# A change to a kernel

A Trainium2 kernel in raw Bass. Each change is traced through the code before it is run; then its result is given, and at the end why.

## The inputs

From the reference program:

~~~python
D_MODEL = 2048
BATCH = 1
SEQ = 256
DEPTH = 2
CHUNK = 64
N_MIXERS = 2
N_ATTN_LAYERS = (DEPTH + 1) // 2
N_GLA_LAYERS = DEPTH // 2
DIFF_HEAD_DIM = 128
DIFF_HEADS = D_MODEL // (2 * DIFF_HEAD_DIM)
Q_BLOCK = 128
GLA_HEADS = 4
GLA_KEY_DIM = D_MODEL // 2
GLA_VAL_DIM = D_MODEL
GLA_DK = GLA_KEY_DIM // GLA_HEADS
GLA_DV = GLA_VAL_DIM // GLA_HEADS
GLA_GATE_RANK = 16
GLA_GATE_TAU = 16.0
D_FF = 4 * D_MODEL
DN_ALPHA = (2.0 * DEPTH) ** 0.25
DN_BETA = (8.0 * DEPTH) ** -0.25
LN_EPS = 1e-5
RMS_EPS = 1e-6
kernel_name = "hybrid_diffattn_gla_deepnorm_encoder"
_drawn_inputs = setup_inputs
def setup_inputs(seed: int = 0) -> dict:
    key = jax.random.key(seed)
    ks = jax.random.split(key, 20)
    D = D_MODEL
    NA, NG = N_ATTN_LAYERS, N_GLA_LAYERS
    def nrm(k, shape, scale):
        return jax.random.normal(k, shape, jnp.float32) * scale
    x = nrm(ks[0], (BATCH, SEQ, D), 1.0)
    qk_cols = 4 * DIFF_HEADS * DIFF_HEAD_DIM
    v_cols = 2 * DIFF_HEADS * DIFF_HEAD_DIM
    attn_w_qkv = jnp.concatenate(
        [nrm(ks[1], (NA, D, qk_cols), D ** -0.5),
         nrm(ks[2], (NA, D, v_cols), D ** -0.5 * DN_BETA)], axis=-1)
    attn_w_o = nrm(ks[3], (NA, v_cols, D), v_cols ** -0.5 * DN_BETA)
    attn_lambda = nrm(ks[4], (NA, 4, DIFF_HEAD_DIM), 0.1)
    attn_subln = 1.0 + nrm(ks[5], (NA, 2 * DIFF_HEAD_DIM), 0.01)
    gla_w_in = jnp.concatenate(
        [nrm(ks[6], (NG, D, 2 * GLA_KEY_DIM), D ** -0.5),
         nrm(ks[7], (NG, D, GLA_VAL_DIM), D ** -0.5 * DN_BETA),
         nrm(ks[8], (NG, D, GLA_VAL_DIM), D ** -0.5),
         nrm(ks[9], (NG, D, GLA_GATE_RANK), D ** -0.5)], axis=-1)
    gla_w_gk2 = nrm(ks[10], (NG, GLA_GATE_RANK, GLA_KEY_DIM), GLA_GATE_RANK ** -0.5)
    gla_b_gk = nrm(ks[11], (NG, GLA_KEY_DIM), 0.01)
    gla_norm = 1.0 + nrm(ks[12], (NG, GLA_DV), 0.01)
    gla_w_o = nrm(ks[13], (NG, GLA_VAL_DIM, D), GLA_VAL_DIM ** -0.5 * DN_BETA)
    mlp_w1 = nrm(ks[14], (DEPTH, D, D_FF), D ** -0.5 * DN_BETA)
    mlp_w2 = nrm(ks[15], (DEPTH, D_FF, D), D_FF ** -0.5 * DN_BETA)
    ln_g = 1.0 + nrm(ks[16], (DEPTH, 2, D), 0.01)
    ln_b = nrm(ks[17], (DEPTH, 2, D), 0.01)
    return {"x": x,
            "attn_w_qkv": attn_w_qkv, "attn_w_o": attn_w_o,
            "attn_lambda": attn_lambda, "attn_subln": attn_subln,
            "gla_w_in": gla_w_in, "gla_w_gk2": gla_w_gk2, "gla_b_gk": gla_b_gk,
            "gla_norm": gla_norm, "gla_w_o": gla_w_o,
            "mlp_w1": mlp_w1, "mlp_w2": mlp_w2,
            "ln_g": ln_g, "ln_b": ln_b}
def setup_inputs(seed=0):
    import zlib
    import numpy as np
    out = dict(_drawn_inputs(seed))
    spreads = {}
    factors = {'attn_subln': 8.0, 'gla_b_gk': 8.0, 'gla_norm': 8.0, 'ln_g': 2.692, 'ln_b': 2.732}
    for name, (base, spread) in spreads.items():
        noise = np.random.default_rng([zlib.crc32(name.encode()), seed]).standard_normal(out[name].shape)
        drawn = base * np.exp(spread * noise) if base else spread * noise
        out[name] = __import__('jax').numpy.asarray(drawn.astype(out[name].dtype))
    for name, factor in factors.items():
        out[name] = (out[name] * factor).astype(out[name].dtype)
    return out
~~~

## The kernel

This version passes the check below. Parts that the changes do not touch are left out, as marked.

~~~python
import math
from contextlib import ExitStack
import concourse.bass as bass
from concourse import mybir
F32 = mybir.dt.float32
F32R = mybir.dt.float32r
ALU = mybir.AluOpType
ACT = mybir.ActivationFunctionType
P = 128
D = 2048
SEQ = 256
TB = SEQ // P
KT = D // P
COLS = 512
TILES = 4
KPT = KT // TILES
QUARTERS = D // COLS
DEPTH = 2
FF = 4 * D
CHUNKS = FF // D
CHUNK = 64
HEADS = 8
DH = 128
PAIRS = HEADS // 2
# ... lines 25 to 34 left out
GLA_Q_SCALE = DK ** -0.5
ALPHA = (2.0 * DEPTH) ** 0.25
LN_EPS = 1e-5
RMS_EPS = 1e-6
G_WO = 3 * PAIRS
G_MLP = [G_WO + QUARTERS, 0]
G_GLA = G_MLP[0] + 8 * CHUNKS
G_VR = G_GLA + 4
G_GWO = G_VR + 2 * GLA_HEADS
G_MLP[1] = G_GWO + QUARTERS
COLS_MLP = [2 * PAIRS, 2 * PAIRS + 4 * CHUNKS + 4]
COLS_GLA = 2 * PAIRS + 4 * CHUNKS
RES_MLP = [QUARTERS, 2 * QUARTERS + 4 * CHUNKS]
RES_GWO = QUARTERS + 4 * CHUNKS
ROWS_WO = PAIRS
ROWS_MLP = [ROWS_WO + QUARTERS, 0]
ROWS_VR = ROWS_MLP[0] + 4 * CHUNKS
ROWS_GWO = ROWS_VR + 2 * GLA_HEADS
ROWS_MLP[1] = ROWS_GWO + QUARTERS
LN_BANKS = (5, 6, 7)
def build(nc, x, attn_w_qkv, attn_w_o, attn_lambda, attn_subln, gla_w_in, gla_w_gk2, gla_b_gk,
          gla_norm, gla_w_o, mlp_w1, mlp_w2, ln_g, ln_b, out):
    ctx = ExitStack()
    with ctx:
# ... lines 59 to 62 left out
        raw = sb("raw", [P, TILES, KPT, COLS])
        hi = sb("hi", [P, TILES, KPT, COLS], F32R)
        lo = sb("lo", [P, TILES, KPT, COLS], F32R)
        X = sb("X", [P, KT, 2, SEQ], F32R)
        res = sb("res", [P, TB, D])
        f_bytes = KT * 2 * SEQ * 4
        f_at = nc.sbuf_base
        F_hold = sb("F_hold", [P, f_bytes // 4])
        F = nc.alloc_sbuf_tensor_at("F", [P, KT, 2, SEQ], F32R, offset=f_at)
        G = nc.alloc_sbuf_tensor_at("G", [P, GLA_HEADS, DKT, 4, SEQ], F32, offset=f_at)
        G_QD, G_KI, G_D, G_R = range(4)
        wz_hi = sb("wz_hi", [P, KT, RANK], F32R)
        wz_lo = sb("wz_lo", [P, KT, RANK], F32R)
# ... lines 76 to 78 left out
        ln_stats = sb("ln_stats", [P, TB, QUARTERS, 6])
# ... lines 80 to 91 left out
        chunk_decay = sb("chunk_decay", [P, GLA_HEADS * DKT, 2])
        def part(at, *dims):
            n = math.prod(dims)
            v = work[:, at:at + n]
            if len(dims) == 1:
                return v
            names = "abc"[:len(dims)]
            return v.rearrange(f"p ({' '.join(names)}) -> p {' '.join(names)}",
                               **{k: d for k, d in zip(names, dims)})
# ... lines 101 to 106 stand in the diff
        probs = part(3072, 2, 384)
        mixed = part(3840, 384)
        mixedT = part(4224, 2, 384)
        o_norm = part(4992, 2, 2, SEQ)
        mask = part(6016, 384)
        subln = part(6400, 256)
        qk_half = part(6656, 2, SEQ)
        lam_rows = part(4992, 4, DH)
        wz_raw = part(2048, KT, RANK)
        cum = part(0, GLA_HEADS * DKT, SEQ)
        gate = part(2048, GLA_HEADS * DKT, SEQ)
        gk_tmp = part(4096, GLA_HEADS * DKT, SEQ)
        to_last = part(4096, GLA_HEADS * DKT, 3, CHUNK)
        zT = part(4096, SEQ)
        w_gk2 = part(4352, KEY)
        z_half = part(5376, SEQ)
        scan_mask = part(6144, SEQ)
        gla_half = part(2048, 2, 2, SEQ)
        gla_qk = part(3072, 2, 2, SEQ)
        keys = part(0, DKT, 4, SEQ)
        gla_v = part(2048, TB, DV)
        silu_r = part(3072, TB, DV)
        sig = part(4096, DV)
        pairT = part(4608, 384)
        gla_o = part(4992, TB, DV)
        gla_gain = part(6016, DV)
        ps = ctx.enter_context(nc.psum_tensor("ps", [P, 8, COLS], F32))
        x_loaded = [sem(f"x_loaded{q}") for q in range(QUARTERS)]
        raw_full = [sem(f"raw_full{j}") for j in range(TILES)]
# ... lines 136 to 142 left out
        lo_ready = sem("lo_ready")
        w_used = sem("w_used")
        first_block_done = sem("first_block_done")
        half_copied = sem("half_copied")
        halves_added = sem("halves_added")
# ... lines 148 to 155 left out
        res_scaled = sem("res_scaled")
        squared = sem("squared")
        f_hi = sem("f_hi")
        f_lo = sem("f_lo")
# ... lines 160 to 217 left out
        def blk(t):
            return slice(t * P, (t + 1) * P)
        def place(L, i):
            return (i % TB, i // TB) if L == 0 else (i // QUARTERS, i % QUARTERS)
        block = ctx.enter_context(nc.Block())
        @block.sync
        def _(sp):
            def load_group(g, w, col, row=0):
                for j in range(TILES):
                    sp.wait_ge(lo_ready, 4 * g + j - 3)
                    sp.dma_start(raw[:, j], w[:, bass.ds(row + KPT * j, KPT), bass.ds(col, COLS)]
                                 ).then_inc(raw_full[j], 16)
            for q in range(QUARTERS):
# ... lines 231 to 233 left out
                sp.dma_start(raw[:, q], w_qkv[:, KPT * q:KPT * (q + 1), 0:COLS]).then_inc(raw_full[q], 16)
# ... lines 235 to 262 left out
            sp.wait_ge(out_stored, 16 * TB * QUARTERS)
        @block.gpsimd
        def _(pool):
# ... lines 266 to 268 left out
            def scale_residual(L):
                for i in range(TB * QUARTERS):
# ... lines 271 to 273 left out
                    pool.tensor_scalar(r, r, ALPHA, None, ALU.mult).then_inc(res_scaled, 1)
# ... lines 275 to 354 left out
        def _(pe):
            def mm(o, w, m, start, stop):
                return pe.matmul(o, w, m, start=start, stop=stop)
            def rows_pass(g, t, acts, after=None):
                acc = ps[:, 4 * t, :]
                for j in range(TILES):
                    if t == 0:
                        pe.wait_ge(lo_ready, 4 * g + j + 1)
                    for k in range(KPT):
                        a = 4 * j + k
                        first, last = a == 0, a == KT - 1
# ... lines 366 to 368 left out
                    if t == 1:
                        m.then_inc(w_used, 1)
# ... lines 371 to 374 left out
            def rows_late(g, acts, ready, bank_free, after=None):
                for t, tiles in ((0, (0, 1, 2)), (1, (0, 1, 2)), (0, (3,)), (1, (3,))):
                    for j in tiles:
                        if j == 0:
                            pe.wait_ge(*bank_free[t])
                        if t == 0:
                            pe.wait_ge(lo_ready, 4 * g + j + 1)
                            pe.wait_ge(*ready(j))
                        acc = ps[:, 4 * t, :]
# ... lines 384 to 388 left out
                        if t == 1:
                            m.then_inc(w_used, 1)
# ... lines 391 to 394 left out
            def cols_group(g, par, acts, after=None):
                for j in range(TILES):
                    pe.wait_ge(lo_ready, 4 * g + j + 1)
                    for k in range(KPT):
                        a = 4 * j + k
                        first, last = a == 0, a == KT - 1
                        for i in range(4):
                            acc = ps[:, 4 * par + i, :]
                            if first:
                                mm(acc, hi[:, j, k, blk(i)], acts[:, a, :, :], True, False)
                            m = mm(acc[:, 0:SEQ], lo[:, j, k, blk(i)], acts[:, a, 0, :], False, False)
                            if not first:
                                m = mm(acc, hi[:, j, k, blk(i)], acts[:, a, :, :], False, last)
                        if k == KPT - 1:
                            m.then_inc(w_used, 1)
                        if after and (j, k) in after:
                            after[j, k]()
            def turn_quarter(L, i):
# ... lines 413 to 419 left out
                for b in range(QUARTERS):
                    m = pe.transpose(ps[:, LN_BANKS[i % 3], blk(b)], res[:, t, blk(4 * q + b)], ident[:, :])
                m.then_inc(ln_turned, 1)
            def cols_by_block(g, L, after=None):
                turn = {(0, 1, 3): 4, (0, 3, 0): 5, (1, 0, 1): 6, (1, 1, 1): 7}
                for t in range(TB):
                    for j in range(TILES):
                        if t == 0:
                            pe.wait_ge(hi_ready, 4 * g + j + 1)
                        else:
                            pe.wait_ge(lo_ready, 4 * g + j + 1)
                        pe.wait_ge(x_lo, 8 * L + QUARTERS * t + j + 1)
                        for k in range(KPT):
                            a = 4 * j + k
                            for i in range(4):
                                acc = ps[:, i, :].rearrange("p (s t) -> p s t", s=2)
                                m = mm(acc[:, :, blk(t)], hi[:, j, k, blk(i)], X[:, a, :, blk(t)], t == 0 and a == 0, False)
                                if t:
                                    m = mm(acc[:, 0, :], lo[:, j, k, blk(i)], X[:, a, 0, :], False, a == KT - 1)
                            if t == 1 and k == KPT - 1:
                                m.then_inc(w_used, 1)
# ... lines 441 to 444 left out
            def first_group():
                turn = {(0, 0): 2, (0, 1): 3, (1, 0): 4, (1, 1): 5, (2, 0): 6, (2, 1): 7}
                for j in range(TILES):
                    pe.wait_ge(hi_ready, j + 1)
                    pe.wait_ge(x_lo, 2 * j + 2)
                    for k in range(KPT):
                        a = 4 * j + k
                        for i in range(4):
                            mm(ps[:, i, :], hi[:, j, k, blk(i)], X[:, a, :, :], a == 0, False)
                        if (j, k) in turn:
                            turn_quarter(0, turn[j, k])
                    pe.wait_ge(lo_ready, j + 1)
                    for k in range(KPT):
                        a = 4 * j + k
                        for i in range(4):
                            m = mm(ps[:, i, 0:SEQ], lo[:, j, k, blk(i)], X[:, a, 0, :], False, a == KT - 1)
                    m.then_inc(w_used, 1)
# ... lines 462 to 464 left out
            def scores(n, hp, c):
                pe.wait_ge(halves_added, 4 * c + 4)
                if hp:
                    pe.wait_ge(maxes, 4 * n)
                for s in range(2):
                    i = 2 * hp + s
                    mm(ps[:, 1 + s, 0:P], qT[:, i, blk(0)], kT[:, i, blk(0)], True, True)
                    m = mm(ps[:, 1 + s, P:P + SEQ], qT[:, i, blk(1)], kT[:, i, :], True, True)
                m.then_inc(scores_done, 1)
            def turn_mixed(n, hp):
                pe.wait_ge(mixed_ready, n + 1)
                for b in range(3):
                    m = pe.transpose(ps[:, 3 + 4 * hp, blk(b)], mixed[:, blk(b)], ident[:, :])
                m.then_inc(mixed_turned, 1)
            def weigh_values(n, hp, c):
# ... lines 480 to 482 left out
                mm(o[:, 0:SEQ], mixedT[:, hp, blk(0)], v_rows[:, 0, col], True, True)
                mm(o[:, SEQ:], mixedT[:, hp, blk(1)], v_rows[:, 0, col], True, False)
                mm(o[:, SEQ:], mixedT[:, hp, blk(2)], v_rows[:, 1, col], False, True).then_inc(pv_done, 1)
            def turn_output(n, hp):
# ... lines 487 to 490 left out
                for e in range(2):
                    for t in range(TB):
                        m = pe.transpose(bank[:, e * SEQ + t * P:e * SEQ + (t + 1) * P],
                                         o_norm[:, hp, t, blk(e)], ident[:, :])
                m.then_inc(o_turned, 1)
            def v_group(g, c):
                pe.wait_ge(halves_added, 4 * c + 2)
                rows_pass(g, 0, X, {(0, 1): lambda: scores(2 * c, 0, c)})
                pe.wait_ge(halves_added, 4 * c + 4)
                rows_pass(g, 1, X, {(1, 0): lambda: scores(2 * c + 1, 1, c), (1, 1): lambda: turn_mixed(2 * c, 0)})
            first_group()
            pe.wait_ge(x_lo, 8)
            cols_group(1, 1, X)
            with pe.Fori(0, PAIRS - 1) as c:
# ... lines 505 to 508 left out
                cols_group(3 * c + 3, 0, X, {
# ... lines 510 to 514 left out
                cols_group(3 * c + 4, 1, X)
            c = PAIRS - 1
            v_group(3 * c + 2, c)
            rows_late(G_WO, F, lambda j: (o_lo, 2 * j + 2), ((v_copied, 2 * c + 1), (v_copied, 2 * c + 2)), {
# ... lines 519 to 521 left out
            def out_groups(g0, r0, n, acts):
                with pe.Fori(0, n) as q:
                    pe.wait_ge(res_added, 2 * q + (2 * r0 - 1))
                    rows_pass(q + g0, 0, acts)
                    pe.wait_ge(res_added, 2 * q + 2 * r0)
                    rows_pass(q + g0, 1, acts)
# ... lines 528 to 533 left out
                    return
                rows_pass(g, 1, acts, {(1, 1): lambda: (turn_quarter(L, 0), turn_quarter(L, 1)),
                                       (1, 2): lambda: turn_quarter(L, 2), (1, 3): lambda: turn_quarter(L, 3)})
            out_groups(G_WO + 1, 1, QUARTERS - 2, F)
            last_out_group(G_WO + 3, 3, F, 1)
            def up_pair(m, L, g, n, r, first):
                pe.wait_ge(res_added, 2 * r - 1)
                pe.wait_ge(halves_added, 2 * n - 2)
                if first:
# ... lines 543 to 552 stand in the diff
            def mlp(m, L):
                g0, n0, r0 = G_MLP[m], COLS_MLP[m], RES_MLP[m]
                up_pair(m, L, g0, n0, r0, True)
                up_pair(m, L, g0 + 2, n0 + 2, r0, False)
                down_first(m, 0, g0 + 4, n0 + 4, r0)
                out_groups(g0 + 5, r0 + 1, 3, F)
                with pe.Fori(1, CHUNKS - 1) as ch:
                    with pe.Fori(0, 2) as p:
                        up_pair(m, L, 8 * ch + 2 * p + g0, 4 * ch + 2 * p + n0, 4 * ch + r0, False)
                    down_first(m, ch, 8 * ch + (g0 + 4), 4 * ch + (n0 + 4), 4 * ch + r0)
                    with pe.Fori(0, 3) as q:
                        pe.wait_ge(res_added, 8 * ch + 2 * q + (2 * r0 + 1))
                        rows_pass(8 * ch + q + (g0 + 5), 0, F)
                        pe.wait_ge(res_added, 8 * ch + 2 * q + (2 * r0 + 2))
                        rows_pass(8 * ch + q + (g0 + 5), 1, F)
                ch = CHUNKS - 1
                with pe.Fori(0, 2) as p:
                    up_pair(m, L, 2 * p + (g0 + 8 * ch), 2 * p + (n0 + 4 * ch), r0 + 4 * ch, False)
                down_first(m, ch, g0 + 8 * ch + 4, n0 + 4 * ch + 4, r0 + 4 * ch)
                out_groups(g0 + 8 * ch + 5, r0 + 4 * ch + 1, 2, F)
                last_out_group(g0 + 8 * ch + 7, r0 + 4 * ch + 3, F, L + 1)
            mlp(0, 1)
            def gate_inputs():
# ... lines 576 to 578 left out
                for a in range(KT):
                    if a == 0:
                        mm(z, wz_hi[:, a, :], X[:, a, :, :], True, False)
                    m = mm(z[:, 0:SEQ], wz_lo[:, a, :], X[:, a, 0, :], False, False)
                    if a:
                        m = mm(z, wz_hi[:, a, :], X[:, a, :, :], False, a == KT - 1)
                m.then_inc(z_done, 1)
            def gate_scores():
                pe.wait_ge(zT_ready, 1)
                pe.wait_ge(gk2_loaded, 16)
                for i in range(KEY // P):
                    m = mm(ps[:, 4 + i // 2, (i % 2) * SEQ:(i % 2 + 1) * SEQ], w_gk2[0:RANK, blk(i)],
# ... lines 591 to 595 left out
            cols_group(G_GLA + 1, 1, X)
            pe.wait_ge(halves_added, 2 * COLS_GLA + 2)
            cols_group(G_GLA + 2, 0, X)
            pe.wait_ge(halves_added, 2 * COLS_GLA + 4)
            cols_group(G_GLA + 3, 1, X)
            def key_pairs(h):
                pe.wait_ge(keys_staged, h + 1)
                plan = [(0, 0, G_KI, 0), (1, 0, G_D, 0), (2, 0, G_R, 0), (2, 1, G_KI, P), (3, 0, G_R, P), (3, 1, G_D, P)]
                for chunk, sblk, kind, at in plan:
                    col = chunk * CHUNK if sblk == 0 else SEQ + (chunk - 2) * CHUNK
                    for e in range(DKT):
                        m = mm(ps[:, 1, col:col + CHUNK], keys[:, e, kind, at:at + P],
                               keys[:, e, G_QD, chunk * CHUNK:(chunk + 1) * CHUNK], e == 0, e == DKT - 1)
                m.then_inc(pairs_done, 1)
            def weigh_gla(h):
                pe.wait_ge(pairs_masked, h + 1)
                pe.wait_ge(v_copied, 2 * h + (2 * PAIRS + 2))
                mm(ps[:, 2, :], pairT[:, 0:P], gla_v[:, 0, :], True, True)
                mm(ps[:, 3, :], pairT[:, P:2 * P], gla_v[:, 0, :], True, False)
                mm(ps[:, 3, :], pairT[:, 2 * P:3 * P], gla_v[:, 1, :], False, True).then_inc(go_done, 1)
            def turn_gla(h, t):
                pe.wait_ge(go_normed, 2 * h + t + 1)
                for e in range(DV // P):
                    m = pe.transpose(ps[:, 5 + t, blk(e)], gla_o[:, t, blk(e)], ident[:, :])
                m.then_inc(go_turned, 1)
            def r_group(h):
                pe.wait_ge(v_copied, 2 * h + (2 * PAIRS + 1))
                rows_pass(2 * h + (G_VR + 1), 0, X, {(0, 0): lambda: key_pairs(h), (0, 3): lambda: weigh_gla(h)})
                pe.wait_ge(v_copied, 2 * h + (2 * PAIRS + 2))
                rows_pass(2 * h + (G_VR + 1), 1, X)
            pe.wait_ge(halves_added, 2 * COLS_GLA + 6)
            rows_pass(G_VR, 0, X)
            pe.wait_ge(halves_added, 2 * COLS_GLA + 8)
            rows_pass(G_VR, 1, X)
            with pe.Fori(0, GLA_HEADS - 1) as h:
                r_group(h)
                pe.wait_ge(r_gated, 2 * h + 1)
                rows_pass(2 * h + (G_VR + 2), 0, X, {(0, 3): lambda: turn_gla(h, 0)})
                pe.wait_ge(r_gated, 2 * h + 2)
                rows_pass(2 * h + (G_VR + 2), 1, X, {(1, 0): lambda: turn_gla(h, 1)})
            h = GLA_HEADS - 1
            r_group(h)
            rows_late(G_GWO, F, lambda j: (go_lo, 2 * j + 2), ((r_gated, 2 * h + 1), (r_gated, 2 * h + 2)), {
                (0, 2): lambda: turn_gla(h, 0), (1, 0): lambda: turn_gla(h, 1)})
            out_groups(G_GWO + 1, RES_GWO + 1, QUARTERS - 2, F)
            last_out_group(G_GWO + 3, RES_GWO + 3, F, 3)
            mlp(1, 3)
        @block.scalar
        def _(act):
            def split_hi(g, j):
                act.wait_ge(raw_full[j], 16 * g + 16)
                if not isinstance(g, int) or g:
                    act.wait_ge(w_used, 4 * g + j - 3)
                act.activation(hi[:, j], raw[:, j], ACT.Copy).then_inc(hi_ready, 1)
            def split_some(g, n):
                for j in range(n):
                    split_hi(g, j)
            def split_all(g):
                split_some(g, TILES)
            def copy_halves(g, n, par, dst, slots=2, scale=1.0):
                act.wait_ge(w_used, 4 * g + 4)
                for s in range(2):
                    if slots == 1:
                        if s or not isinstance(n, int) or n:
                            act.wait_ge(halves_added, 2 * n + s)
                    elif not isinstance(n, int) or n:
                        act.wait_ge(halves_added, 2 * n + s - 1)
                    b = 4 * par + 2 * s
                    d = dst if slots == 1 else dst[:, s]
                    act.activation(d, ps[:, b:b + 2, SEQ:], ACT.Copy, scale=scale).then_inc(half_copied, 1)
            def x_hi_quarter(L, i):
                t, q = place(L, i)
                act.wait_ge(ln_turned, 8 * L + i + 1)
                act.activation(X[:, 4 * q:4 * q + 4, 0, blk(t)],
                               ps[:, LN_BANKS[i % 3], :].rearrange("p (b t) -> p b t", t=P),
                               ACT.Copy).then_inc(x_hi, 1)
            for i in range(TB * QUARTERS):
                x_hi_quarter(0, i)
                if i % 2:
                    split_hi(0, i // 2)
# ... lines 676 to 682 left out
            def copy_mixedT(n, hp):
                act.wait_ge(mixed_turned, n + 1)
                act.activation(mixedT[:, hp, :], ps[:, 3 + 4 * hp, 0:384], ACT.Copy).then_inc(mixedT_ready, 1)
            def squares(n, hp):
                act.wait_ge(pv_done, n + 1)
                for t in range(TB):
                    act.activation(o_norm[:, hp, t, :], ps[:, 5 + hp, t * SEQ:(t + 1) * SEQ], ACT.Square,
                                   accum_out=sq_sum[:, hp, t:t + 1]).then_inc(sq_done, 1)
            def o_hi_head(n, hp):
                act.wait_ge(o_turned, n + 1)
                act.activation(F[:, bass.ds(2 * n, 2), 0, :],
                               ps[:, 7 - 2 * hp, :].rearrange("p (e t) -> p e t", e=2), ACT.Copy).then_inc(o_hi, 1)
            def copy_v(k, bank_done, dst):
                act.wait_ge(*bank_done)
                act.activation(dst, ps[:, 4 * k, :], ACT.Copy).then_inc(v_copied, 1)
            def v_window(g, c):
                exps(2 * c, 0)
                copy_v(0, (first_block_done, c + 1), v_rows[:, 0, :])
                split_hi(g + 1, 0)
                exps(2 * c + 1, 1)
                copy_mixedT(2 * c, 0)
                split_hi(g + 1, 1)
                copy_v(1, (w_used, 4 * g + 4), v_rows[:, 1, :])
                split_hi(g + 1, 2)
                split_hi(g + 1, 3)
            split_some(1, 3)
            copy_halves(0, 0, 0, qk_half, 1, Q_SCALE)
            act.wait_ge(small_loaded, 64)
            act.activation(wz_hi[:, :, :], wz_raw, ACT.Copy).then_inc(wz_hi_ready, 1)
            act.wait_ge(lam_dots, 2)
            act.activation(lam_parts[:, 2:4], lam_parts[:, 0:2], ACT.Exp).then_inc(lam_exps, 1)
            split_hi(1, 3)
            split_some(2, 3)
            copy_halves(1, 1, 1, qk_half, 1)
            split_hi(2, 3)
            with act.Fori(0, PAIRS - 1) as c:
                v_window(3 * c + 2, c)
                g = 3 * c + 3
                split_hi(g + 1, 0)
                copy_mixedT(2 * c + 1, 1)
                squares(2 * c, 0)
                split_hi(g + 1, 1)
                squares(2 * c + 1, 1)
                split_hi(g + 1, 2)
                o_hi_head(2 * c, 0)
                o_hi_head(2 * c + 1, 1)
                copy_halves(g, 2 * c + 2, 0, qk_half, 1, Q_SCALE)
                split_hi(g + 1, 3)
                split_some(g + 2, 3)
                copy_halves(g + 1, 2 * c + 3, 1, qk_half, 1)
                split_hi(g + 2, 3)
            c = PAIRS - 1
# ... lines 735 to 739 left out
            split_hi(G_WO + 1, 0)
            o_hi_head(2 * c + 1, 1)
            for j in range(1, TILES):
                split_hi(G_WO + 1, j)
            with act.Fori(0, 2) as q:
                split_all(q + (G_WO + 2))
            def ln_window(g, L):
                if L == 4:
                    return
                split_hi(g + 1, 0)
                split_hi(g + 1, 1)
                x_hi_quarter(L, 0)
                x_hi_quarter(L, 1)
                split_hi(g + 1, 2)
                x_hi_quarter(L, 2)
                x_hi_quarter(L, 3)
                split_hi(g + 1, 3)
# ... lines 757 to 783 stand in the diff
            mlp(0, 1)
            split_hi(G_GLA + 1, 0)
            split_hi(G_GLA + 1, 1)
            act.wait_ge(z_done, 1)
            act.activation(z_half[0:RANK, :], ps[0:RANK, 4, SEQ:], ACT.Copy).then_inc(z_half_copied, 1)
            split_hi(G_GLA + 1, 2)
            act.wait_ge(gk_done, 1)
            for i in range(KEY // P):
                a = act.activation(gate[:, i, :], ps[:, 4 + i // 2, (i % 2) * SEQ:(i % 2 + 1) * SEQ],
                                   ACT.Identity, bias=b_gk[:, i:i + 1])
# ... lines 794 to 800 left out
            split_hi(G_GLA + 1, 3)
# ... lines 802 to 804 left out
            copy_halves(G_GLA, COLS_GLA, 0, gla_half)
            split_some(G_GLA + 2, 3)
# ... lines 807 to 815 left out
            for u in range(1, 4):
                if u > 1:
                    split_some(G_GLA + 1 + u, 3)
                copy_halves(G_GLA + u, COLS_GLA + u, u % 2, gla_half)
                split_hi(G_GLA + 1 + u, 3)
            def o_hi_gla(h, t):
                act.wait_ge(go_turned, 2 * h + t + 1)
                act.activation(F[:, bass.ds(4 * h, 4), 0, blk(t)],
                               ps[:, 5 + t, :].rearrange("p (e t) -> p e t", t=P), ACT.Copy).then_inc(go_hi, 1)
            def exp_r_block(h, t):
                act.wait_ge(*((first_block_done, 2 * h + (ROWS_VR + 2)) if t == 0
                              else (w_used, 8 * h + 4 * (G_VR + 2))))
# ... lines 828 to 830 left out
            def r_window(h, last=False):
                act.wait_ge(pairs_done, h + 1)
                act.activation(pairT, ps[:, 1, 0:384], ACT.Copy).then_inc(pairs_copied, 1)
                exp_r_block(h, 0)
                split_hi(2 * h + (G_VR + 2), 0)
                act.wait_ge(go_done, h + 1)
                for t in range(TB):
                    act.activation(gla_o[:, t, :], ps[:, 2 + t, :], ACT.Square,
                                   accum_out=sq_sum[:, 0, t:t + 1]).then_inc(gsq_done, 1)
                split_hi(2 * h + (G_VR + 2), 1)
                split_hi(2 * h + (G_VR + 2), 2)
                if last:
                    exp_r_block(h, 1)
                split_hi(2 * h + (G_VR + 2), 3)
                if not last:
# ... lines 846 to 848 left out
            split_all(G_VR + 1)
            copy_v(1, (w_used, 4 * G_VR + 4), gla_v[:, 1, :])
            with act.Fori(0, GLA_HEADS - 1) as h:
# ... lines 852 to 855 left out
                split_all(2 * h + (G_VR + 3))
                copy_v(1, (w_used, 8 * h + 4 * (G_VR + 3)), gla_v[:, 1, :])
# ... lines 858 to 861 left out
            split_all(G_GWO + 1)
            with act.Fori(0, 2) as q:
                split_all(q + (G_GWO + 2))
# ... lines 865 to 867 left out
        def _(dve):
            def split_lo(g, j):
                dve.wait_ge(hi_ready, 4 * g + j + 1)
                dve.tensor_tensor(lo[:, j], raw[:, j], hi[:, j].bitcast(F32), ALU.subtract).then_inc(lo_ready, 1)
            def split_some(g, n):
                for j in range(n):
                    split_lo(g, j)
            def split_all(g):
                split_some(g, TILES)
            def x_lo_quarter(L, i):
                t, q = place(L, i)
                dve.wait_ge(x_hi, 8 * L + i + 1)
                dve.tensor_tensor(X[:, 4 * q:4 * q + 4, 1, blk(t)],
                                  ps[:, LN_BANKS[i % 3], :].rearrange("p (b t) -> p b t", t=P),
                                  X[:, 4 * q:4 * q + 4, 0, blk(t)].bitcast(F32), ALU.subtract).then_inc(x_lo, 1)
            def add_residual(t, col, done):
                dve.wait_ge(*done)
                d = res[:, t, bass.ds(col, COLS)]
                dve.tensor_tensor(d, d, ps[:, 4 * t, :], ALU.add).then_inc(res_added, 1)
            for i in range(TB * QUARTERS):
# ... lines 888 to 927 left out
            def o_lo_head(n, hp):
                dve.wait_ge(o_hi, n + 1)
                dve.tensor_tensor(F[:, bass.ds(2 * n, 2), 1, :],
                                  ps[:, 7 - 2 * hp, :].rearrange("p (e t) -> p e t", e=2),
                                  F[:, bass.ds(2 * n, 2), 0, :].bitcast(F32), ALU.subtract).then_inc(o_lo, 1)
            def add_halves(n, par, dst, scale=None):
                for s in range(2):
                    dve.wait_ge(half_copied, 2 * n + (s + 1))
                    b = 4 * par + 2 * s
                    left = ps[:, b:b + 2, 0:SEQ]
                    if scale is None:
                        dve.tensor_tensor(dst[:, 2 * s:2 * s + 2, :], left, qk_half, ALU.add).then_inc(halves_added, 1)
                    else:
                        dve.scalar_tensor_tensor(out=dst[:, 2 * s:2 * s + 2, :], in0=left, scalar=scale, in1=qk_half,
                                                 op0=ALU.mult, op1=ALU.add).then_inc(halves_added, 1)
# ... lines 943 to 951 left out
            split_some(1, 3)
# ... lines 953 to 959 left out
            dve.tensor_tensor(wz_lo[:, :, :], wz_raw, wz_hi[:, :, :].bitcast(F32), ALU.subtract).then_inc(set_up, 1)
            dve.tensor_scalar(subln, subln, 1.0 - LAM_INIT, None, ALU.mult).then_inc(set_up, 1)
            dve.wait_ge(lam_exps, 1)
            dve.tensor_scalar(neg_lam[:, :], lam_parts[:, 3:4], lam_parts[:, 2:3], LAM_INIT,
                              ALU.subtract, ALU.subtract).then_inc(set_up, 1)
            split_lo(1, 3)
            split_some(2, 3)
            add_halves(1, 1, kT)
            split_lo(2, 3)
            with dve.Fori(0, PAIRS - 1) as c:
# ... lines 970 to 980 left out
                split_some(g + 2, 3)
                add_halves(2 * c + 3, 1, kT)
                split_lo(g + 2, 3)
            c = PAIRS - 1
# ... lines 985 to 991 left out
            def stats_of(t, q, r, static):
# ... lines 993 to 995 left out
                else:
                    dve.bn_stats(ln_stats[:, t, bass.ds(q, 1), :].rearrange("p a b -> p (a b)"),
                                 res[:, t, bass.ds(COLS * q, COLS)]).then_inc(ln_dve, 1)
            def out_window(g, q, r, rows, with_stats, static=False, late=False, split=0):
                if late:
                    for j in range(split, TILES - 1):
                        split_lo(g + 1, j)
                add_residual(0, COLS * q, (first_block_done, rows + 1))
                if with_stats:
                    stats_of(0, q, r, static)
                if late:
                    split_lo(g + 1, 3)
                else:
                    split_all(g + 1)
                add_residual(1, COLS * q, (w_used, 4 * g + 4))
                if with_stats:
                    stats_of(1, q, r, static)
            LN_STEPS = 2 * QUARTERS + TB * (1 + QUARTERS)
# ... lines 1014 to 1021 left out
            def centre(L, t, q):
                c = slice(q * COLS, (q + 1) * COLS)
                dve.scalar_tensor_tensor(out=res[:, t, c], in0=res[:, t, c], scalar=ln_mean_var[:, t, 0:1],
                                         in1=ln_gb[:, 0, c], op0=ALU.subtract, op1=ALU.mult).then_inc(ln_dve, 1)
# ... lines 1026 to 1032 left out
            def ln_at(L, t):
                return LN_STEPS * (L - 1) + (2 * QUARTERS - 1 + t) + t * (1 + QUARTERS)
            def ln_window(g, r, rows, L):
                q = QUARTERS - 1
# ... lines 1037 to 1047 left out
                add_residual(1, COLS * q, (w_used, 4 * g + 4))
                stats_of(1, q, r, True)
                ln_start(L, 1)
                for i in range(QUARTERS):
                    centre(L, 1, i)
                    scale(L, 1, i)
                    if L < 4:
                        x_lo_quarter(L, 3 + i)
                        if i > 1:
                            split_lo(g + 1, i - 1)
                if L < 4:
                    x_lo_quarter(L, 7)
                    split_lo(g + 1, 3)
            dve.wait_ge(res_scaled, 8)
            out_window(G_WO, 0, 0, ROWS_WO, True, True, True, 2)
# ... lines 1063 to 1074 stand in the diff
                    dve.wait_ge(halves_added, 2 * n + (s + 1))
                    dve.scalar_tensor_tensor(out=mlp_hidden[:, s], in0=mlp_hidden[:, s], scalar=0.0,
                                             in1=mlp_hidden[:, s], op0=ALU.max, op1=ALU.mult).then_inc(squared, 1)
# ... lines 1078 to 1102 stand in the diff
                ln_window(g0 + 8 * ch + 7, r0 + 4 * ch + 3, w0 + 4 * ch + 3, L + 1)
            mlp(0, 1)
            split_lo(G_GLA + 1, 0)
            split_lo(G_GLA + 1, 1)
            dve.wait_ge(z_half_copied, 1)
            dve.tensor_tensor(zT[0:RANK, :], ps[0:RANK, 4, 0:SEQ], z_half[0:RANK, :], ALU.add).then_inc(zT_ready, 1)
            split_lo(G_GLA + 1, 2)
            dve.wait_ge(gk_act, 4)
            dve.scalar_tensor_tensor(out=gate, in0=gate, scalar=0.0, in1=gk_tmp, op0=ALU.min, op1=ALU.subtract
                                     ).then_inc(gate_ready, 1)
            dve.wait_ge(gate_ready, 1)
            dve.wait_ge(consts_ready, 8)
            for i in range(GLA_HEADS * DKT):
                dve.tensor_tensor_scan(cum[:, i, :], scan_mask, gate[:, i, :], 0.0, ALU.mult, ALU.add
                                       ).then_inc(scanned, 1)
            split_lo(G_GLA + 1, 3)
            dve.wait_ge(scanned, 8)
            cc = cum.rearrange("p i (c t) -> p i c t", t=CHUNK)
            dve.tensor_tensor(to_last, cc[:, :, 0:3, CHUNK - 1:CHUNK].to_broadcast([P, GLA_HEADS * DKT, 3, CHUNK]),
                              cc[:, :, 0:3, :], ALU.subtract).then_inc(to_last_ready, 1)
            def gla_q(u):
                n = COLS_GLA + u
                if u:
                    dve.wait_ge(q_ready, 2 * u)
                for s in range(2):
                    dve.wait_ge(half_copied, 2 * n + s + 1)
                    b = 4 * (u % 2) + 2 * s
                    dve.tensor_tensor(gla_qk[:, s], ps[:, b:b + 2, 0:SEQ], gla_half[:, s], ALU.add
                                      ).then_inc(halves_added, 1)
                dve.wait_ge(decays_ready, 1)
                for s in range(2):
                    dve.wait_ge(halves_added, 2 * n + s + 1)
                    qd = G[:, 2 * u + s, :, G_QD, :]
                    dve.scalar_tensor_tensor(out=qd, in0=gla_qk[:, s], scalar=GLA_Q_SCALE, in1=qd,
                                             op0=ALU.mult, op1=ALU.mult).then_inc(q_ready, 1)
            def gla_k_sums(u):
                n = COLS_GLA + 2 + u
                dve.wait_ge(q_ready, 4)
                if u:
                    dve.wait_ge(key_step, 16 * u)
                for s in range(2):
                    dve.wait_ge(half_copied, 2 * n + s + 1)
                    b = 4 * (u % 2) + 2 * s
                    dve.tensor_tensor(gla_qk[:, s], ps[:, b:b + 2, 0:SEQ], gla_half[:, s], ALU.add
                                      ).then_inc(halves_added, 1)
            def gla_k(u):
                n = COLS_GLA + 2 + u
                dve.wait_ge(decays_ready, 5)
                for s in range(2):
                    h = 2 * u + s
                    step = 8 * h
                    dve.wait_ge(halves_added, 2 * n + s + 1)
                    k = gla_qk[:, s]
                    k4 = k.rearrange("p e (b c t) -> p e b c t", b=2, c=2)
# ... lines 1157 to 1175 left out
            split_some(G_GLA + 2, 3)
            gla_q(1)
            split_lo(G_GLA + 2, 3)
            split_some(G_GLA + 3, 3)
# ... lines 1180 to 1182 left out
            split_some(G_GLA + 4, 3)
# ... lines 1184 to 1186 left out
            split_all(G_VR + 1)
# ... lines 1188 to 1198 left out
            def r_window(h, last=False):
# ... lines 1200 to 1206 left out
                if not last:
# ... lines 1208 to 1211 left out
                if last:
                    split_lo(2 * h + (G_VR + 2), 3)
                norm_gla(h, 1)
            def o_lo_gla(h, t):
                dve.wait_ge(go_hi, 2 * h + (t + 1))
                dve.tensor_tensor(F[:, bass.ds(4 * h, 4), 1, blk(t)],
                                  ps[:, 5 + t, :].rearrange("p (e t) -> p e t", t=P),
                                  F[:, bass.ds(4 * h, 4), 0, blk(t)].bitcast(F32), ALU.subtract).then_inc(go_lo, 1)
            with dve.Fori(0, GLA_HEADS - 1) as h:
# ... lines 1221 to 1223 left out
                split_all(2 * h + (G_VR + 3))
# ... lines 1225 to 1228 left out
            dve.wait_ge(res_scaled, 24)
            out_window(G_GWO, 0, RES_GWO, ROWS_GWO, True, True, True)
            with dve.Fori(1, QUARTERS - 1) as q:
                out_window(q + G_GWO, q, q + RES_GWO, q + ROWS_GWO, True)
# ... lines 1233 to 1255 left out
~~~

## The check

Each version is built for the chip and then run in the instruction-level simulator with its race detector on. The run must end, and the outputs must be finite and agree with the reference within bounds. A version can fail by a data race, a semaphore race, a deadlock, NaN or inf, wrong values, a read of memory that it has not written, or a refusal by the build. The simulator fills memory that was never written with NaN and refuses most reads of bytes that still belong to an earlier tile. The race detector takes semaphore waits and drains, with what follows from them, as order. Queue order serves between TensorE's matmuls and transposes, except in the row-tile case below; on another engine it does not order a compute instruction's write after an earlier compute instruction's read, whatever the distance. It also counts as data races, when nothing orders them, two engines on one PSUM bank and 32-partition quadrant, reads included; two matmuls from different row tiles of one tiling mode into one bank and quadrant; and two Pool instructions in which different Q7 cores both read or both write the same 16 partitions, the cores being counted from each operand's start partition. A wait on an engine's compute instruction covers its earlier compute instructions. Most reads of SBUF or PSUM bytes last written under another tensor's name are refused, padding included.

## Change 1, to the kernel above

~~~diff
--- before.py
+++ after.py
@@ -101,6 +101,7 @@
         ln_gb = part(0, 2, D)
         mlp_half = part(4096, 2, 2, SEQ)
         mlp_hidden = part(5120, 2, 2, SEQ)
+        hidden = [part(5120, 4, SEQ), part(4096, 4, SEQ)]
         qT = part(0, 4, SEQ)
         kT = part(1024, 4, SEQ)
         v_rows = part(2048, TB, COLS)
@@ -543,10 +544,23 @@
                     cols_by_block(g, L)
                     pe.wait_ge(x_lo, 8 * L + 8)
                 else:
-                    cols_group(g, 0, X)
+                    up_group(g, 0)
                 pe.wait_ge(res_added, 2 * r)
                 pe.wait_ge(halves_added, 2 * n)
-                cols_group(g + 1, 1, X)
+                up_group(g + 1, 1)
+            def up_group(g, par):
+                for j in range(TILES):
+                    pe.wait_ge(lo_ready, 4 * g + j + 1)
+                    for k in range(KPT):
+                        a = 4 * j + k
+                        first, last = a == 0, a == KT - 1
+                        for i in range(4):
+                            acc = ps[:, 4 * par + i // 2, (i % 2) * SEQ:(i % 2 + 1) * SEQ]
+                            mm(acc, hi[:, j, k, blk(i)], X[:, a, 0, :], first and i % 2 == 0, False)
+                            mm(acc, hi[:, j, k, blk(i)], X[:, a, 1, :], False, False)
+                            m = mm(acc, lo[:, j, k, blk(i)], X[:, a, 0, :], False, last and i % 2 == 1)
+                        if k == KPT - 1:
+                            m.then_inc(w_used, 1)
             def down_first(m, ch, g, n, r):
                 rows_late(g, F, lambda j: (f_lo, 8 * ch + (32 * m + 2 * j + 2)),
                           ((halves_added, 2 * n - 2), (halves_added, 2 * n)))
@@ -757,27 +771,47 @@
                 for i in range(QUARTERS, TB * QUARTERS):
                     x_hi_quarter(L, i)
             ln_window(G_WO + 3, 1)
-            def up_window(g, n, par, k, fk):
+            def first_up_window(g, n, k):
                 split_some(g + 1, 3)
-                copy_halves(g, n, par, mlp_half)
+                copy_halves(g, n, 0, mlp_half)
                 split_hi(g + 1, 3)
                 for s in range(2):
                     act.wait_ge(squared, k + (s + 1))
-                    act.activation(F[:, bass.ds(fk + 2 * s, 2), 0, :], mlp_hidden[:, s], ACT.Copy).then_inc(f_hi, 1)
+                    act.activation(F[:, 2 * s:2 * s + 2, 0, :], mlp_hidden[:, s], ACT.Copy).then_inc(f_hi, 1)
+            def up_window(g, n, e, k, fk, hidden_free):
+                split_some(g + 1, 3)
+                act.wait_ge(w_used, 4 * g + 4)
+                act.wait_ge(*hidden_free)
+                act.activation(hidden[e].rearrange("p (b i) t -> p b (i t)", b=2), ps[:, 4 * e:4 * e + 2, :],
+                               ACT.Relu).then_inc(halves_added, 2)
+                act.wait_ge(halves_added, 2 * n + 2)
+                act.activation(hidden[e], hidden[e], ACT.Square).then_inc(squared, 2)
+                split_hi(g + 1, 3)
+                act.wait_ge(squared, k + 2)
+                act.activation(F[:, bass.ds(fk, 4), 0, :], hidden[e], ACT.Copy).then_inc(f_hi, 2)
             def mlp(m, L):
                 g0, n0 = G_MLP[m], COLS_MLP[m]
-                with act.Fori(0, CHUNKS - 1) as ch:
+                k0 = 32 * m
+                first_up_window(g0, n0, k0)
+                up_window(g0 + 1, n0 + 1, 1, k0 + 2, 4, (halves_added, 2 * n0 + 2))
+                up_window(g0 + 2, n0 + 2, 0, k0 + 4, 8, (f_lo, k0 + 2))
+                up_window(g0 + 3, n0 + 3, 1, k0 + 6, 12, (f_lo, k0 + 4))
+                with act.Fori(0, 4) as q:
+                    split_all(q + (g0 + 5))
+                with act.Fori(1, CHUNKS - 1) as ch:
                     with act.Fori(0, 2) as p:
                         for e in range(2):
-                            up_window(8 * ch + 2 * p + (g0 + e), 4 * ch + 2 * p + (n0 + e), e,
-                                      8 * ch + 4 * p + (32 * m + 2 * e), 8 * p + 4 * e)
+                            k = 8 * ch + 4 * p + (k0 + 2 * e)
+                            up_window(8 * ch + 2 * p + (g0 + e), 4 * ch + 2 * p + (n0 + e), e, k, 8 * p + 4 * e,
+                                      (f_lo, k - 2))
                     with act.Fori(0, 4) as q:
                         split_all(8 * ch + q + (g0 + 5))
                 ch = CHUNKS - 1
                 with act.Fori(0, 2) as p:
                     for e in range(2):
-                        up_window(2 * p + (g0 + e + 8 * ch), 2 * p + (n0 + e + 4 * ch), e,
-                                  4 * p + (32 * m + 2 * e + 8 * ch), 8 * p + 4 * e)
+                        k = 4 * p + (k0 + 2 * e + 8 * ch)
+                        up_window(2 * p + (g0 + e + 8 * ch), 2 * p + (n0 + e + 4 * ch), e, k, 8 * p + 4 * e,
+                                  (f_lo, k - 2))
                 with act.Fori(0, 3) as q:
                     split_all(q + (g0 + 8 * ch + 5))
                 ln_window(g0 + 8 * ch + 7, L + 1)
@@ -1063,12 +1097,11 @@
             with dve.Fori(1, QUARTERS - 1) as q:
                 out_window(q + G_WO, q, q, q + ROWS_WO, True)
             ln_window(G_WO + 3, 3, ROWS_WO + 3, 1)
-            def up_window(g, n, par, k, fk):
+            def first_up_window(g, n, k):
                 split_some(g + 1, 3)
-                dve.wait_ge(lo_ready, 4 * g + 7)
                 for s in range(2):
                     dve.wait_ge(half_copied, 2 * n + (s + 1))
-                    b = 4 * par + 2 * s
+                    b = 2 * s
                     dve.tensor_tensor(mlp_hidden[:, s], ps[:, b:b + 2, 0:SEQ], mlp_half[:, s], ALU.add
                                       ).then_inc(halves_added, 1)
                 for s in range(2):
@@ -1078,25 +1111,35 @@
                 split_lo(g + 1, 3)
                 for s in range(2):
                     dve.wait_ge(f_hi, k + (s + 1))
-                    dve.tensor_tensor(F[:, bass.ds(fk + 2 * s, 2), 1, :], mlp_hidden[:, s],
-                                      F[:, bass.ds(fk + 2 * s, 2), 0, :].bitcast(F32), ALU.subtract
+                    dve.tensor_tensor(F[:, 2 * s:2 * s + 2, 1, :], mlp_hidden[:, s],
+                                      F[:, 2 * s:2 * s + 2, 0, :].bitcast(F32), ALU.subtract
                                       ).then_inc(f_lo, 1)
+            def up_window(g, e, k, fk):
+                split_all(g + 1)
+                dve.wait_ge(f_hi, k + 2)
+                dve.tensor_tensor(F[:, bass.ds(fk, 4), 1, :], hidden[e], F[:, bass.ds(fk, 4), 0, :].bitcast(F32),
+                                  ALU.subtract).then_inc(f_lo, 2)
             def mlp(m, L):
                 g0, n0, r0, w0 = G_MLP[m], COLS_MLP[m], RES_MLP[m], ROWS_MLP[m]
-                with dve.Fori(0, CHUNKS - 1) as ch:
+                k0 = 32 * m
+                first_up_window(g0, n0, k0)
+                for u in range(1, 4):
+                    up_window(g0 + u, u % 2, k0 + 2 * u, 4 * u)
+                dve.wait_ge(res_scaled, 8 * (L + 1))
+                out_window(g0 + 4, 0, r0, w0, False, True, True)
+                with dve.Fori(1, QUARTERS) as q:
+                    out_window(q + (g0 + 4), q, q + r0, q + w0, False)
+                with dve.Fori(1, CHUNKS - 1) as ch:
                     with dve.Fori(0, 2) as p:
                         for e in range(2):
-                            up_window(8 * ch + 2 * p + (g0 + e), 4 * ch + 2 * p + (n0 + e), e,
-                                      8 * ch + 4 * p + (32 * m + 2 * e), 8 * p + 4 * e)
-                    dve.wait_ge(res_scaled, 8 * (L + 1))
+                            up_window(8 * ch + 2 * p + (g0 + e), e, 8 * ch + 4 * p + (k0 + 2 * e), 8 * p + 4 * e)
                     out_window(8 * ch + (g0 + 4), 0, 4 * ch + r0, 4 * ch + w0, False, True, True)
                     with dve.Fori(1, QUARTERS) as q:
                         out_window(8 * ch + q + (g0 + 4), q, 4 * ch + q + r0, 4 * ch + q + w0, False)
                 ch = CHUNKS - 1
                 with dve.Fori(0, 2) as p:
                     for e in range(2):
-                        up_window(2 * p + (g0 + e + 8 * ch), 2 * p + (n0 + e + 4 * ch), e,
-                                  4 * p + (32 * m + 2 * e + 8 * ch), 8 * p + 4 * e)
+                        up_window(2 * p + (g0 + e + 8 * ch), e, 4 * p + (k0 + 2 * e + 8 * ch), 8 * p + 4 * e)
                 out_window(g0 + 8 * ch + 4, 0, r0 + 4 * ch, w0 + 4 * ch, True, True, True)
                 with dve.Fori(1, QUARTERS - 1) as q:
                     out_window(q + (g0 + 8 * ch + 4), q, q + (r0 + 4 * ch), q + (w0 + 4 * ch), True)
~~~

### Trace

**Step 1. The diff, hunk by hunk.**
- Views: `hidden[0]` is `work` columns 5120..6143 (the bytes of `mlp_hidden`). `hidden[1]` is 4096..5119 (the bytes of `mlp_half`).
- PE: `cols_group` gives way to `up_group` for every MLP up group except the first of each MLP. It uses banks 4·par and 4·par+1, with [128, 256] outputs two to a bank, and increments `w_used`.
- ACT: `first_up_window` keeps `copy_halves`. The new `up_window` does Relu, Square and Copy, and increments `halves_added`, `squared` and `f_hi` by 2. `mlp` peels chunk 0.
- DVE: `first_up_window` keeps the add and the square but loses the `lo_ready` wait. The new `up_window` only splits weights and writes F's low part, with `f_lo` +2. The `res_scaled` wait moves to chunk 0 only.

**Step 2. Accumulation in `up_group`.** Are two groups in one bank safe? At a=0, i=0 has `first and i % 2 == 0`, so start clears the whole bank's bits. Then i=1 starts with False, finds its columns clear and overwrites. Later terms add. The Trainium skill's PSUM page allows exactly this: `first_mm` only on the first matmul in the bank, with disjoint columns. The three products hi·Xhi, hi·Xlo and lo·Xhi match the old sum.

**Step 3. PSUM reuse.** Group n waits on `halves_added` 2n−2 for par 0, and group n+1 waits on 2n. Each group ends with +2 (DVE 1+1, or ACT 2), so group n is let in after group n−2 has been read. For MLP 0, n0=8: group 10 (banks 0, 1) waits for 18, which is group 8 done; group 11 waits for 20, which is group 9 done. `down_first` at n=12 waits for 22 and 24, which free banks 0 and 4. Group 9 touches bank 5 of `LN_BANKS`, but only after `pe.wait_ge(x_lo, 8 * L + 8)`. The ACT read waits for `w_used` 4g+4. No bank conflict appears.

**Step 4. SBUF reuse of `hidden`.** Group u=1 overwrites `mlp_half` after `(halves_added, 2 * n0 + 2)`, by which time both DVE adds have read it. u=2 waits for `f_lo` k0+2 (u=0 finished), u=3 for k0+4 (u=1 finished), and u=4 with k=k0+8 for k0+6 (u=2 finished, the last user of `hidden[0]`). In the last chunk, u=15 has k=k0+30 and waits for k0+28, which is u=13 finished. Each parity is covered. Square waits on Relu through `halves_added` 2n+2, Copy waits on `squared` k+2, and DVE reads after `f_hi` k+2.

**Step 5. Two engines incrementing one semaphore.** Could `halves_added` or `squared` be met by the wrong increment? ACT's first `halves_added` increment follows its wait for DVE's two, and its first `squared` increment follows the wait for k0+2 in `first_up_window`. The increments are therefore sequenced inside an MLP. Rewriting F in the next chunk follows `w_used` 4g+4 of a later PE group, and so follows the earlier down groups.

**Step 6. Waits that left with removed code.** `dve.wait_ge(lo_ready, 4 * g + 7)` ordered DVE behind its own earlier work. In the first window, the `half_copied` wait follows ACT's wait on `w_used` 4g+4, and PE's increment there follows `lo_ready` 4g+4. Earlier DVE reads of those columns are thus covered. `res_scaled` 8(L+1) is constant over the chunks of one MLP, so one wait suffices.

**Step 7. Increments that left with removed code.** The old `up_window` called `copy_halves` for all 16 up groups, and that function does `.then_inc(half_copied, 1)` twice. The new `up_window` never touches `half_copied`. Who still counts on it?
- Attention: eight calls (indices 0 to 7) give 16.
- MLP 0 formerly gave 32, for a total of 48. Now only `first_up_window` gives 2, for a total of 18.

Within MLP 0 the first window waits on `half_copied` 2·8+1=17 and 18, and both are met. No other printed wait in MLP 0 uses it, so MLP 0 runs through.

**Step 8. The next consumer.** `gla_q(0)` has n = COLS_GLA = 2·4 + 4·4 = 24 and issues `dve.wait_ge(half_copied, 2 * n + s + 1)`, which is 49 for s=0. The diff changes neither `COLS_GLA` nor this line. On ACT, `copy_halves(G_GLA, COLS_GLA, 0, gla_half)` waits on `halves_added` 47 and then 48. That semaphore did reach 16+32=48, since the new Relu increments it by 2. Both copies therefore run, and `half_copied` reaches 20. DVE still needs 49.

**Step 9. Can anything raise it further?** ACT's next call, u=1, waits for `halves_added` 2·25−1=49. That increment comes only from DVE's add, which sits behind the wait for 49 on `half_copied`. PE stops likewise at `pe.wait_ge(halves_added, 2 * COLS_GLA + 2)` = 50. Some ACT and DVE lines around here are left out. They are unchanged, though, and the old index 2n+s+1 agrees exactly with the printed calls: 48 before this point, then 49. Thirty increments are gone and nothing in the diff replaces them.

**Step 10. Remaining places.** The Relu operands agree at [128, 2, 512] on both sides, reading PSUM and writing fp32 SBUF, which ScalarE may do. For increments of 2, the Trainium skill says compute semaphores step by 1 without calling a larger step an error. MLP 1's first window would also wait for `half_copied` 57 with the same shortage.

**Step 11. Weighing.** The PSUM packing, the `hidden` buffers and the shared semaphores close. The `half_copied` shortage holds on every schedule: DVE stands at 49 with the semaphore at 20, ACT waits on DVE's `halves_added` 49, and PE waits on 50. The forecast is a hang at the start of the GLA layer's query projections, after MLP 0 completes.

Verdict before the run: it deadlocks (chance of passing: 3 in 100).

### Result

The version deadlocked.

~~~text
DeadlockException: Deadlock detected!
simulate(): machine quiescent with 10 timeline(s) still parked — deadlock:
  Core 0: DVE waits for ACT, ACT waits for DVE.
  The program has branches, so an instruction said to be still to come may never run.
  Core 0: DVE is stuck at I-11421 (TensorTensor, kernel.py:1173): half_copied (Sem118) is 20 and must be >= 49. ACT I-9666 (Activation, kernel.py:679) would add 1, but ACT is stuck at it; 7 more instructions would add to it.
  Core 0: ACT is stuck at I-9666 (Activation, kernel.py:679): halves_added (Sem119) is 48 and must be >= 49. DVE I-11421 (TensorTensor, kernel.py:1173) would add 1, but DVE is stuck at it; 16 more instructions would add to it.
  Core 0: PL is stuck at I-762 (TensorCopy, kernel.py:324): key_step (Sem165) is 0 and must be >= 32. DVE I-11462 (TensorTensor, kernel.py:1204) would add 1, but comes 23 instructions after I-11421, where DVE is stuck; 31 more instructions would add to it.
  Core 0: PE is stuck at I-5120 (EventSemaphore, just before kernel.py:358): halves_added (Sem119) is 48 and must be >= 50. ACT I-9963 (Activation, kernel.py:785) would add 2, but comes 150 instructions after I-966
~~~

## Trying a fix

Steps 7 to 9 found this fault: DVE's printed limit of 49 on `half_copied`, with the semaphore at 20, is step 8's; ACT's 49 and PE's 50 on `halves_added` are step 9's. PE's line is cut. Lowering all later `half_copied` limits by 30 supplies the cure, MLP 1's included.

~~~diff
--- before.py
+++ after.py
@@ -1101,5 +1101,5 @@
                 split_some(g + 1, 3)
                 for s in range(2):
-                    dve.wait_ge(half_copied, 2 * n + (s + 1))
+                    dve.wait_ge(half_copied, 2 * n + (s + 1) - 30 * (k // 32))
                     b = 2 * s
                     dve.tensor_tensor(mlp_hidden[:, s], ps[:, b:b + 2, 0:SEQ], mlp_half[:, s], ALU.add
@@ -1169,5 +1169,5 @@
                     dve.wait_ge(q_ready, 2 * u)
                 for s in range(2):
-                    dve.wait_ge(half_copied, 2 * n + s + 1)
+                    dve.wait_ge(half_copied, 2 * n + s + 1 - 30)
                     b = 4 * (u % 2) + 2 * s
                     dve.tensor_tensor(gla_qk[:, s], ps[:, b:b + 2, 0:SEQ], gla_half[:, s], ALU.add
@@ -1185,5 +1185,5 @@
                     dve.wait_ge(key_step, 16 * u)
                 for s in range(2):
-                    dve.wait_ge(half_copied, 2 * n + s + 1)
+                    dve.wait_ge(half_copied, 2 * n + s + 1 - 30)
                     b = 4 * (u % 2) + 2 * s
                     dve.tensor_tensor(gla_qk[:, s], ps[:, b:b + 2, 0:SEQ], gla_half[:, s], ALU.add
~~~

MLP 0's window keeps limits 17 and 18. The four GLA groups then wait for 19 to 26, and MLP 1's first window for 27 and 28, each met by its own copy. `halves_added` keeps its old totals of 48 and 56, so its waits stand. The remaining risk is a left-out wait on `half_copied`, or a race first reached in GLA or MLP 1; MLP 1 otherwise repeats the order of MLP 0, so passing is likely. Chance of passing: 88 in 100.

The patched version passed the check.

The run confirms that the three lowered `half_copied` limits together cure the fault; no run tested one alone, and the patched version was not run on a chip. Nothing is silenced: each wait still demands the copy it reads. No overlap and no part of the change is given up. The literal 30 is tied to `CHUNKS`, so another chunk count would need another offset. No further printed wait needs mending.

## Why change 1 failed

A wait needs increments that add up to at least its threshold; the rule comes from the code, where a `then_inc` raises the count and `wait_ge` blocks below its limit. Before the change all up groups called `copy_halves`, so group number and copy count agreed. A chip would hang too, since the Trainium skill's page "Debugging Trainium Hangs" names unsatisfiable semaphore waits as a cause.

The trace in hindsight. The trace's forecast was right, and steps 7 to 9 decided it. Step 9 passed over left-out ACT and DVE lines, but supported itself with the old numbering, and the message's 20 confirms it. Step 10's further shortage, MLP 1 waiting for 57, is real in the failing code though not run; the patch makes that wait 27. The patched version keeps the bank packing, the `hidden` reuse and the increments of 2 of steps 2 to 6 and 10, so the check accepts them; that settles nothing about a chip.

To carry over. When a change removes some increments of a cumulative semaphore, recount the total at every later wait on it, including waits in unchanged code whose thresholds come from a shared group index.
